# A change to a kernel

A Trainium2 kernel in Tile for eight cores. Each change is traced through the code before it is run; then its result is given, and at the end why.

## The inputs

From the reference program:

~~~python
D_MODEL = 1024
BATCH = 1
SEQ = 1024
DEPTH = 2
GROUP_WIDTH = D_MODEL // 2
D_MIX = 3 * GROUP_WIDTH
BLOCK = 128
RMS_EPS = 1e-6
NEG_INF = -1e30
MLA_HEADS = 8
MLA_NOPE_DIM = 64
MLA_ROPE_DIM = 32
MLA_QK_DIM = MLA_NOPE_DIM + MLA_ROPE_DIM
MLA_V_DIM = 64
MLA_Q_LORA = 256
MLA_KV_LORA = 128
ROPE_THETA = 10000.0
CONV_DIM = GROUP_WIDTH
CONV_WIDTH = 3
SWA_HEADS = 8
SWA_KV_HEADS = 2
SWA_GROUP = SWA_HEADS // SWA_KV_HEADS
SWA_HEAD_DIM = 64
SWA_WINDOW = 128
IN_SPLITS = (
    MLA_Q_LORA, MLA_KV_LORA, MLA_ROPE_DIM, GROUP_WIDTH,
    CONV_DIM, CONV_DIM, CONV_DIM, GROUP_WIDTH,
    SWA_HEADS * SWA_HEAD_DIM, SWA_KV_HEADS * SWA_HEAD_DIM,
    SWA_KV_HEADS * SWA_HEAD_DIM, GROUP_WIDTH,
)
IN_COLS = sum(IN_SPLITS)
kernel_name = "hymba_mla_shortconv_swa_hybrid"
_drawn_inputs = setup_float32
def setup_float32(seed: int = 0) -> dict:
    key = jax.random.key(0)
    ks = jax.random.split(key, 14)
    f32 = jnp.float32
    def nrm(k, shape, scale):
        return jax.random.normal(k, shape, f32) * scale
    def gain(k, n):
        return 1.0 + 0.02 * jax.random.normal(k, (DEPTH, n), f32)
    return {
        "x": jax.random.normal(ks[0], (BATCH, SEQ, D_MODEL), f32),
        "norm_g": gain(ks[1], D_MODEL),
        "w_in": nrm(ks[2], (DEPTH, D_MODEL, IN_COLS), D_MODEL ** -0.5),
        "mla_q_a_norm": gain(ks[3], MLA_Q_LORA),
        "mla_w_qb": nrm(ks[4], (DEPTH, MLA_Q_LORA, MLA_HEADS * MLA_QK_DIM), MLA_Q_LORA ** -0.5),
        "mla_kv_a_norm": gain(ks[5], MLA_KV_LORA),
        "mla_w_kvb": nrm(ks[6], (DEPTH, MLA_KV_LORA, MLA_HEADS * (MLA_NOPE_DIM + MLA_V_DIM)), MLA_KV_LORA ** -0.5),
        "mla_q_norm": gain(ks[7], MLA_QK_DIM),
        "mla_k_norm": gain(ks[8], MLA_QK_DIM),
        "conv_w": nrm(ks[9], (DEPTH, CONV_WIDTH, CONV_DIM), CONV_WIDTH ** -0.5),
        "swa_q_norm": gain(ks[10], SWA_HEAD_DIM),
        "swa_k_norm": gain(ks[11], SWA_HEAD_DIM),
        "swa_sinks": nrm(ks[12], (DEPTH, SWA_HEADS), 0.5),
        "w_out": nrm(ks[13], (DEPTH, D_MIX, D_MODEL), D_MIX ** -0.5),
    }
def setup_float32(seed=0):
    import zlib
    import numpy as np
    out = dict(_drawn_inputs(seed))
    spreads = {}
    factors = {'norm_g': 2.693,
     'mla_q_a_norm': 8.0,
     'mla_kv_a_norm': 8.0,
     'mla_q_norm': 8.0,
     'mla_k_norm': 8.0,
     'swa_q_norm': 8.0,
     'swa_k_norm': 8.0,
     'swa_sinks': 200.0}
    for name, (base, spread) in spreads.items():
        noise = np.random.default_rng([zlib.crc32(name.encode()), seed]).standard_normal(out[name].shape)
        drawn = base * np.exp(spread * noise) if base else spread * noise
        out[name] = __import__('jax').numpy.asarray(drawn.astype(out[name].dtype))
    for name, factor in factors.items():
        out[name] = (out[name] * factor).astype(out[name].dtype)
    return out
def setup_inputs():
    return {k: jnp.asarray(v).astype(jnp.bfloat16) for k, v in setup_float32(0).items()}
~~~

## The kernel

This version passes the check below. Parts that the changes do not touch are left out, as marked.

~~~python
import numpy as np
import ml_dtypes
import concourse.bass as bass
import concourse.tile as tile
from concourse import mybir
from concourse.libnrt import PhysicalAddress, get_dma_mask_from_physical, logical_to_physical_core_id
from concourse.kernels.custom_comms.operand import DstId, remote_transfer
A = mybir.AluOpType
F = mybir.ActivationFunctionType
BF = mybir.dt.bfloat16
H = mybir.dt.float16
F32 = mybir.dt.float32
X = mybir.AxisListType.X
POOL = mybir.EngineType.Pool
GROUPS = [list(range(8))]
# ... lines 16 to 20 left out
def _tables():
# ... lines 22 to 29 left out
    t["c128"] = np.concatenate([eye, blk, m, m.T], axis=1).astype(bf16)
# ... lines 31 to 34 left out
    bias = np.zeros((4, 128, 4, 256), np.float32)
    for first in range(2):
        for p in range(2):
            for s in range(4):
                h = (s % 2) * 2 + s // 2
                v = valid & ((kk >= 128) | (first == 0))
                bias[first * 2 + p, :, s] = np.where(v, -slopes[p * 4 + h] * dist, NEG)
    t["bias"] = bias.reshape(4 * 128, 1024).astype(bf16)
# ... lines 43 to 46 left out
    t["rope"] = np.concatenate([co, co, -si, si, flag], axis=1).astype(np.float32)
# ... lines 48 to 50 left out
def kernel(tc, ins, outs):
    nc = tc.nc
    T = _tables()
    D = {n: nc.inline_tensor(v, name="tab_" + n) for n, v in T.items()}
    out = outs[0][0]
    x_in = ins["x"][0]
    w_in, w_out = ins["w_in"], ins["w_out"]
    pid = nc.sync.partition_id()
    par = pid % 2
    vpid = nc.vector.partition_id()
    from contextlib import ExitStack
    with ExitStack() as es:
        cp = es.enter_context(tc.sbuf_pool(name="const", bufs=1))
        wp = es.enter_context(tc.sbuf_pool(name="w", bufs=1))
        ap_ = es.enter_context(tc.sbuf_pool(name="act", bufs=1))
        sp = es.enter_context(tc.sbuf_pool(name="small", bufs=2))
        pp = es.enter_context(tc.psum_pool(name="ps", bufs=1))
        nc.scalar.preload_act_table_set("natural_log_exp_and_others")
        def psF(shape, dt=F32):
            return pp.tile(shape, dt, name="psF", tag="F", bufs=8)
        x_bf = ap_.tile([128, 1024], BF, name="x_bf")
        nc.sync.dma_start(out=x_bf[:], in_=x_in)
        gx = cp.tile([128, 2, 1024], BF, name="gx")
        nc.scalar.dma_start(out=gx[:, 0, :], in_=ins["norm_g"][0:1, :].to_broadcast([128, 1024]))
        S_ = K()
        S_.ga = cp.tile([128, 6], BF, name="ga")
        nc.scalar.dma_start(out=S_.ga[:, 0:4], in_=ins["mla_q_a_norm"].rearrange("l (c p) -> p (l c)", p=128))
        nc.scalar.dma_start(out=S_.ga[:, 4:6], in_=ins["mla_kv_a_norm"].rearrange("l p -> p l"))
        c128 = cp.tile([128, 4, 128], BF, name="c128")
        nc.scalar.dma_start(out=c128[:].rearrange("p a b -> p (a b)"), in_=D["c128"][:, :])
# ... lines 81 to 85 left out
        onec = cp.tile([128, 1], BF, name="onec")
        nc.vector.memset(onec[:], 1.0)
        rope = cp.tile([128, 65], F32, name="rope")
        flag = rope[:, 64:65]
        bias = [cp.tile([128, 4, 256], BF, name=f"bias{b}") for b in range(2)]
        W = [K(), K()]
        prev_dma = []
        def wload(out, in_, eng=None):
            d = (eng or nc.sync).dma_start(out=out, in_=in_)
            if len(prev_dma) >= 4:
                tc.add_manual_dep(d.ins, prev_dma[-4].ins.name,
# ... lines 97 to 100 left out
        def load_weights(l, part):
            w = W[l]
            win = w_in[l].rearrange("(k p) n -> p k n", p=128)
            if part == 0:
                w.lat = wp.tile([128, 8, 416], BF, name=f"wlat{l}")
                w.qb = wp.tile([128, 2, 768], BF, name=f"wqb{l}")
                w.kvb = wp.tile([128, 1024], BF, name=f"wkvb{l}")
                for i in range(4):
                    wload(w.lat[:, 2 * i:2 * i + 2], win[:, 2 * i:2 * i + 2, 0:416])
                wload(w.kvb[:], ins["mla_w_kvb"][l])
                wload(w.qb[:], ins["mla_w_qb"][l].rearrange("(k p) n -> p k n", p=128))
            elif part == 1:
                w.sq = wp.tile([128, 8, 256], BF, name=f"wsq{l}", tag="wsq")
                w.skv = wp.tile([128, 8, 2, 64], BF, name=f"wskv{l}", tag="wskv")
                w.sg = wp.tile([128, 8, 256], BF, name=f"wsg{l}", tag="wsg")
                w.c = wp.tile([128, 8, 4, 256], BF, name=f"wc{l}", tag="wc")
                w.gm = wp.tile([128, 8, 512], BF, name=f"wgm{l}", tag="wgm", bufs=1)
                def half(dst, col):
                    for i in range(2):
                        wload(dst[:, 4 * i:4 * i + 4], win[:, 4 * i:4 * i + 4, bass.ds(col + par * 256, 256)])
                def ld_gm():
                    for i in range(4):
                        wload(w.gm[:, 2 * i:2 * i + 2], win[:, 2 * i:2 * i + 2, 416:928])
# ... lines 124 to 131 stand in the diff
                ld_gm()
                half(w.c[:, :, 3, :], 928 + 3 * 512)
                half(w.c[:, :, 1, :], 928 + 512)
            else:
                w.o = wp.tile([128, 8, 1024], BF, name=f"wo{l}", tag="wo", bufs=2)
                wo = w_out[l].rearrange("(c p) n -> p c n", p=128)
                wod = w_out[l].rearrange("(c q p) n -> p c q n", p=128, q=2)
                for i in range(2):
                    for q in range(2):
# ... lines 141 to 147 stand in the diff
            S_.gc = cp.tile([64, 2, 2], BF, name="gc")
# ... lines 149 to 167 stand in the diff
            nc.vector.tensor_copy(out=gaf[:, :, 2], in_=S_.ga[:, 4:6])
            for l in range(2):
                W[l].glf = gaf[:, l, :]
        def prep_small():
            sc = float(96 ** -0.5)
            g = nc.gpsimd
            cc, ss_ = rope[:, 0:32], rope[:, 32:64]
            gqf = cp.tile([128, 2, 32], F32, name="gqf")
            g.tensor_scalar(out=gqf[:], in0=S_.gq[:], scalar1=sc, scalar2=None, op0=A.mult)
            T4 = cp.tile([128, 2, 4, 32], F32, name="T4")
            for l in range(2):
                for i, src in ((0, gqf), (2, S_.gk)):
# ... lines 180 to 185 stand in the diff
            g.tensor_scalar(out=gcf[:], in0=S_.gc[:, :, 0], scalar1=sc, scalar2=None, op0=A.mult)
            g.tensor_tensor(out=gcol[0:64, :], in0=gcf[:], in1=S_.gc[:, :, 1], op=A.mult)
            gsw = cp.tile([128, 2], F32, name="gsw_")
            g.tensor_scalar(out=gsw[:], in0=S_.gs[:, :, 0], scalar1=0.125, scalar2=None, op0=A.mult)
            gsw2 = cp.tile([128, 2], F32, name="gsw2")
            g.tensor_tensor(out=gsw2[:], in0=gsw[:], in1=S_.gs[:, :, 1], op=A.mult)
            nsink = cp.tile([128, 2, 4], F32, name="nsink")
            for l in range(2):
                g.tensor_scalar(out=nsink[:, l, :].rearrange("p (h m) -> p h m", h=2),
                                in0=S_.sink[:, l, :].rearrange("p (m h) -> p h m", h=2), scalar1=-1.0, scalar2=None,
                                op0=A.mult)
            cwf = cp.tile([128, 2, 2, 3], F32, name="cwf")
# ... lines 198 to 204 stand in the diff
                w.cwf = cwf[:, l]
        def prep_diag(l):
            w = W[l]
            w.dg = cp.tile([128, 2, 3, 128], H, name=f"dg{l}")
            for m in range(2):
                for j in range(3):
                    nc.gpsimd.tensor_scalar(out=w.dg[:, m, j, :], in0=ident16[:], scalar1=w.cwf[:, m, j:j + 1],
                                            scalar2=None, op0=A.mult)
        def load_bias():
            bidx = (7 - pid) // 6
            nc.sync.dma_start(out=bias[1][:].rearrange("p a b -> p (a b)"), in_=D["bias"][bass.ds(par * 128, 128), :])
# ... lines 216 to 223 stand in the diff
        load_weights(1, 0)
        load_weights(1, 1)
        load_weights(1, 2)
        def rsqrt(out_, in_, scale, bias_ap):
            t = sp.tile(list(in_.shape), F32, name="rs_t", tag=f"rs{in_.shape[-1]}")
            nc.scalar.activation(out=t[:], in_=in_, func=F.Ln, bias=bias_ap, scale=scale)
            nc.scalar.activation(out=out_, in_=t[:], func=F.Exp, scale=-0.5)
        def arms():
            for arm in tc.SwitchCoreId([POOL], n=512):
                me = arm.logical % 8
                base = arm.logical - me
# ... lines 235 to 237 left out
                yield me, target, arm
# ... lines 239 to 242 left out
        def pair_send(name, dst, dst_slot, src_of):
            with tc.collective(replica_groups=GROUPS, shared_outs=[dst[:]], sems=1, stream="pair",
                               alternate_barrier_sems=True) as cc:
                for me, target, arm in arms():
                    tr = []
                    for d in range(2):
                        pa, mask = target((me & ~1) | d)
                        mask &= 0x00FF if d == (me & 1) else 0xFF00
                        assert mask.bit_count() == 8
                        tr.append(remote_transfer(dst_ids=[DstId(rid=pa.rid, pnc=pa.pnc)], dma_engine_mask=mask,
                                                  remote_sem=cc.sems[0].sem, src=src_of(d), dst=dst_slot(me & 1)))
                    cc.remote_dma_fused(tr)
                cc.wait_inc(cc.sems[0], 16, acquire=[dst[:]], expected_ns=2500)
        def one_send(dst, src, to, stream, wide=False):
            with tc.collective(replica_groups=GROUPS, shared_outs=[dst[:]], sems=1, stream=stream,
                               alternate_barrier_sems=True) as cc:
                for me, target, arm in arms():
                    pa, mask = target(to(me))
                    assert not wide or mask.bit_count() == 16
                    cc.remote_dma_fused([remote_transfer(
                        dst_ids=[DstId(rid=pa.rid, pnc=pa.pnc)], dma_engine_mask=mask if wide else low8(mask),
                        remote_sem=cc.sems[0].sem, src=src[:], dst=dst[:])])
                cc.wait_inc(cc.sems[0], 16 if wide else 8, acquire=[dst[:]], expected_ns=2500)
        def chip(dst, src, **pat):
            with tc.collective(replica_groups=GROUPS, shared_outs=[dst[:]], sems=1, stream="chip",
# ... lines 268 to 284 stand in the diff
        nc.vector.memset(kTm[96:97, :], 1.0)
        tpar = nc.tensor.partition_id() % 2
# ... lines 287 to 300 stand in the diff
            g = ap_.tile(shape, H, name=name, tag=name)
            nc.vector.tensor_tensor(out=g[:], in0=xc[:], in1=s[:], op=A.mult)
            return g
        warm = cp.tile([128, 512], H, name="warm")
        nc.vector.memset(warm[:], 0.0)
        def heat(n):
            pw = psF([128, 512])
# ... lines 308 to 327 stand in the diff
            nc.vector.tensor_scalar(out=hr[0][:], in0=xgf[:, 0:512], scalar1=r[:], scalar2=None, op0=A.mult)
            nc.scalar.activation(out=hr[1][:], in_=xgf[:, 512:1024], func=F.Copy, scale=r[:])
            hown = ap_.tile([128, 8, 128], H, name="hown", tag="hown")
            for n in range(2):
                pt = psF([128, 4, 128], H)
# ... lines 333 to 343 left out
            else:
                xg = wp.tile([128, 8, 2, 512], BF, name="xg", tag="wo", bufs=2)
            pl = psF([128, 3, 128])
            pm = psF([128, 64])
# ... lines 348 to 356 left out
            lsq = ap_.tile([128, 3, 128], BF, name="lsq", tag="lsq")
            nc.scalar.activation(out=lsq[:], in_=pl[:], func=F.Square)
            lat = ap_.tile([128, 3, 128], H, name="lat", tag="lat")
            for m in (2, 0, 1):
                nc.vector.tensor_scalar(out=lat[:, m, :], in0=pl[:, m, :], scalar1=w.glf[:, m:m + 1], scalar2=None,
                                        op0=A.mult)
# ... lines 363 to 368 stand in the diff
            pkvs = [psF([128, 4, 128]) for n in range(2)]
            for n in range(2):
                nc.tensor.matmul(pkvs[n][:], lhsT=lat[:, 2, :], rhs=w.kvb[:, n * 512:(n + 1) * 512],
                                 start=True, stop=True)
            pqs = []
            for n in range(2):
                pq = psF([128, 4, 96])
                for m in range(2):
# ... lines 377 to 382 stand in the diff
            nc.vector.tensor_scalar(out=eq[:], in0=mkr[:, 32:33], scalar1=EPS / 256, scalar2=EPS * EPS, op0=A.mult,
                                    op1=A.add)
            rkv = sp.tile([128, 1], F32, name="rkv")
            rsqrt(rkv[:], mkr[:, 33:34], 1.0 / 128, epst[:])
            kr2 = sp.tile([128, 32], F32, name="kr2")
            skr = sp.tile([128, 1], F32, name="skr")
            nc.scalar.activation(out=kr2[:], in_=mkr[:, 0:32], func=F.Square, accum_out=skr[:])
            sqk = ap_.tile([128, 8, 64], F32, name="sqk", tag="sqk")
            for n in range(2):
                nc.scalar.activation(out=sqk[:, 4 * n:4 * n + 4], in_=pkvs[n][:, :, 0:64], func=F.Square, scale=rkv[:])
            sqq = ap_.tile([128, 8, 96], F32, name="sqq", tag="sqq")
            for n in range(2):
                nc.scalar.activation(out=sqq[:, 4 * n:4 * n + 4], in_=pqs[n][:], func=F.Square)
            for n in range(2):
                nc.scalar.activation(out=qkv_s[:, 4 * n:4 * n + 4, 192:256], in_=pkvs[n][:, :, 64:128], func=F.Copy,
                                     scale=rkv[:])
            kt = sp.tile([128, 32], F32, name="kt")
            ku = sp.tile([128, 32], F32, name="ku")
            nc.vector.tensor_tensor(out=kt[:], in0=mkr[:, 0:32], in1=w.k1, op=A.mult)
            nc.vector.tensor_tensor(out=ku[:, 0:16], in0=mkr[:, 16:32], in1=w.k2[:, 0:16], op=A.mult)
            nc.vector.tensor_tensor(out=ku[:, 16:32], in0=mkr[:, 0:16], in1=w.k2[:, 16:32], op=A.mult)
            nc.vector.tensor_tensor(out=kt[:], in0=kt[:], in1=ku[:], op=A.add)
            ek = sp.tile([128, 1], F32, name="ek")
            nc.vector.tensor_scalar(out=ek[:], in0=skr[:], scalar1=1.0 / 96, scalar2=EPS, op0=A.mult, op1=A.add)
            q1 = ap_.tile([128, 8, 32], F32, name="q1", tag="q1")
            q2 = ap_.tile([128, 8, 32], F32, name="q2", tag="q2")
            st = sp.tile([128, 16], F32, name="st")
            def qrope(n):
                hs = slice(4 * n, 4 * n + 4)
                nc.vector.tensor_tensor(out=q1[:, hs], in0=pqs[n][:, :, 64:96],
                                        in1=w.t1.unsqueeze(1).to_broadcast([128, 4, 32]), op=A.mult)
                nc.vector.tensor_tensor(out=q2[:, hs, 0:16], in0=pqs[n][:, :, 80:96],
                                        in1=w.t2[:, 0:16].unsqueeze(1).to_broadcast([128, 4, 16]), op=A.mult)
                nc.vector.tensor_tensor(out=q2[:, hs, 16:32], in0=pqs[n][:, :, 64:80],
                                        in1=w.t2[:, 16:32].unsqueeze(1).to_broadcast([128, 4, 16]), op=A.mult)
            qrope(0)
            nc.vector.tensor_reduce(out=st[:, 8:16], in_=sqk[:], axis=X, op=A.add)
            rk = sp.tile([128, 8], F32, name="rk")
            rsqrt(rk[:], st[:, 8:16], 1.0 / 96, ek[:])
            qrope(1)
            nc.vector.tensor_reduce(out=st[:, 0:8], in_=sqq[:], axis=X, op=A.add)
            rq = sp.tile([128, 8], F32, name="rq")
            rsqrt(rq[:], st[:, 0:8], 1.0 / 96, eq[:])
            rkk = sp.tile([128, 8], F32, name="rkk")
            nc.vector.tensor_scalar(out=rkk[:], in0=rk[:], scalar1=rkv[:], scalar2=None, op0=A.mult)
            for n in range(2):
                hs = slice(4 * n, 4 * n + 4)
                nc.vector.tensor_tensor(out=qkv_s[:, hs, 96:160], in0=pkvs[n][:, :, 0:64],
                                        in1=rkk[:, hs].unsqueeze(2).to_broadcast([128, 4, 64]), op=A.mult)
            nc.vector.tensor_tensor(out=qkv_s[:, :, 160:192], in0=kt[:].unsqueeze(1).to_broadcast([128, 8, 32]),
                                    in1=rk[:].unsqueeze(2).to_broadcast([128, 8, 32]), op=A.mult)
            nc.vector.tensor_tensor(out=q1[:], in0=q1[:], in1=q2[:], op=A.add)
            for n in range(2):
                hs = slice(4 * n, 4 * n + 4)
                nc.vector.tensor_tensor(out=qkv_s[:, hs, 0:64], in0=pqs[n][:, :, 0:64],
                                        in1=rq[:, hs].unsqueeze(2).to_broadcast([128, 4, 64]), op=A.mult)
            nc.vector.tensor_tensor(out=qkv_s[:, :, 64:96], in0=q1[:],
                                    in1=rq[:].unsqueeze(2).to_broadcast([128, 8, 32]), op=A.mult)
            qkv = ap_.tile([128, 8, 258], H, name="qkv", tag="qkv")
            chip(qkv, qkv_s, rearrange="R p S f -> S p R f")
            def proj_mm(pc, wt, ms=(0, 1)):
                for m in ms:
                    for k in range(8):
                        nc.tensor.matmul(pc[:, m], lhsT=wt[:, k, m * 128:(m + 1) * 128], rhs=h2[:, :, k, :],
                                         start=(k == 0), stop=(k == 7))
            def ptile():
                return psF([128, 2, 2, 128])
            def fl(pc):
                return pc[:].rearrange("p m b c -> p m (b c)")
            yoc = ap_.tile([128, 2, 2, 128], BF, name="yoc", tag="yoc")
            yos = ap_.tile([128, 2, 2, 128], H, name="yos", tag="yos")
            SW = {}
            def swa1(b):
                nms = sp.tile([128, 4], F32, name="nms")
                pss = [psF([128, 2, 256]) for i in range(2)]
                for i in range(2):
                    nc.tensor.matmul(pss[i][:], lhsT=ident, rhs=bias[b][:, 2 * i:2 * i + 2, :], start=True, stop=False)
# ... lines 460 to 464 left out
                for i in range(2):
                    ps = pss[i]
                    nc.vector.tensor_reduce(out=nms[:, 2 * i:2 * i + 2], in_=ps[:], axis=X, op=A.max, negate=True)
                nc.vector.tensor_tensor(out=nms[:], in0=nms[:], in1=w.nsink, op=A.min)
                tmp = sp.tile([128, 4], F32, name="tmps")
                nc.vector.tensor_tensor(out=tmp[:], in0=nms[:], in1=w.nsink, op=A.subtract)
                SW[b] = (pss, nms, tmp)
            def swaexp(b):
                pss, nms, tmp = SW[b]
                ls = sp.tile([128, 4], F32, name="ls")
                p = ap_.tile([128, 4, 256], H, name="pswa", tag="pswa")
                for hh in range(4):
                    nc.scalar.activation(out=p[:, hh, :], in_=pss[hh // 2][:, hh % 2, :], func=F.Exp,
                                         bias=nms[:, hh:hh + 1], accum_out=ls[:, hh:hh + 1])
                es_ = sp.tile([128, 4], F32, name="es_")
                nc.scalar.activation(out=es_[:], in_=tmp[:], func=F.Exp)
                SW[b] = (p, ls, es_)
            def swa1b(b):
                p, ls, es_ = SW[b]
                nc.vector.tensor_tensor(out=ls[:], in0=ls[:], in1=es_[:], op=A.add)
                rls = sp.tile([128, 4], F32, name="rls")
                nc.vector.reciprocal(out=rls[:], in_=ls[:])
                dl = ap_.tile([128, 4, 128], H, name="dl", tag="dl")
                for s in range(4):
                    nc.vector.tensor_scalar(out=dl[:, s, :], in0=ident16[:], scalar1=rls[:, s:s + 1], scalar2=None,
                                            op0=A.mult)
                SW[b] = (p, dl)
            def swa2(b):
                p, dl = SW[b]
                pTs_ = ap_.tile([128, 8, 128], H, name="pTs_", tag="pTs_")
                for g in range(2):
                    pt = psF([128, 4, 128])
# ... lines 497 to 504 left out
            def swa3(b):
                pTs_ = SW[b]
                po = psF([128, 2, 128])
                for hi in range(2):
                    for m in range(2):
                        for kb in range(2):
                            nc.tensor.matmul(po[64 * hi:64 * hi + 64, m, :], lhsT=vS[:, b + kb, :],
                                             rhs=pTs_[:, 2 * (2 * hi + m) + kb, :], start=(kb == 0), stop=(kb == 1))
                SW[b] = po
            def swa4(b):
# ... lines 515 to 520 stand in the diff
                                 rhs=h2[:, :, k, :], start=(k == 0), stop=(k == 7))
            ssk = ap_.tile([64, 256], BF, name="ssk", tag="ssk")
            nc.scalar.activation(out=ssk[:], in_=pk[0:64, 0:256], func=F.Square)
            pv = psF([128, 2, 64])
            for b in range(2):
# ... lines 526 to 529 left out
            ha = ap_.tile([128, 196], H, name="ha", tag="ha")
            vS = ap_.tile([128, 3, 64], H, name="vS", tag="vS")
            nc.scalar.copy(out=vS[:, 1:3, :], in_=pv[:])
            nc.scalar.copy(out=ha[:, 128:192], in_=pv[:, 1, :])
# ... lines 534 to 536 left out
            for hf in range(2):
                nc.vector.tensor_tensor(out=kT[64 * hf:64 * hf + 64, 128:384], in0=pk[0:64, 0:256], in1=rsk[:],
                                        op=A.mult)
            nc.vector.tensor_copy(out=ha[:, 0:128], in_=kT[:, 256:384])
            psq = ptile()
            proj_mm(psq, w.sq)
            ssq = ap_.tile([128, 2, 256], BF, name="ssq", tag="ssq")
            nc.scalar.activation(out=ssq[:], in_=fl(psq), func=F.Square)
            U = ap_.tile([128, 2, 260], H, name="U", tag="U")
            pc2 = ptile()
            proj_mm(pc2, w.c[:, :, 2, :])
            pmq = psF([128, 2, 256])
            nc.tensor.matmul(pmq[:], lhsT=blk, rhs=ssq[:], start=True, stop=True)
            rsq_ = ap_.tile([128, 2, 256], F32, name="rsq_", tag="rsq_")
            rsqrt(rsq_[:].rearrange("p a b -> p (a b)"), pmq[:].rearrange("p a b -> p (a b)"), 1.0, epst[:])
            qT2 = ap_.tile([128, 2, 2, 128], H, name="qT2", tag="qT2")
            nc.vector.scalar_tensor_tensor(out=qT2[:].rearrange("p a b c -> p a (b c)"), in0=fl(psq), scalar=w.gsw,
# ... lines 554 to 568 stand in the diff
            def tr(dst, c0, b0):
                for b in range(b0, b0 + 4):
                    nc.tensor.transpose(dst[0:96, b * 128:(b + 1) * 128], qkv[:, b, c0:c0 + 96], ident16[:])
            def ev(dst, src, hf, g):
                cs = slice(hf * 512, (hf + 1) * 512)
                if g == "q":
                    nc.vector.tensor_scalar(out=dst[0:96, cs], in0=src[0:96, cs], scalar1=w.gcol, scalar2=None,
                                            op0=A.mult)
                elif hf:
                    nc.vector.tensor_copy(out=dst[0:96, cs], in_=src[0:96, cs])
                else:
                    nc.scalar.copy(out=dst[0:96, cs], in_=src[0:96, cs])
            tr(ptk, 96, 0)
            tr(ptk, 96, 4)
            tr(ptq, 0, 4)
            tr(ptq, 0, 0)
            ev(kTm, ptk, 0, "k")
# ... lines 586 to 591 stand in the diff
                two = t >= 2
                nm = sp.tile([128, 2], H, name="nm", bufs=4)
                nm2 = sp.tile([128, 2, 2], F32, name="nm2") if two else None
                nms_[t] = nm
                for i in range(2):
                    qb = 2 * t + i
                    d0 = qb * 128
                    for kh in range(1 + two):
                        a = kh * 512
                        n = min(d0 + 128, a + 512) - a
                        ps = psF([128, 512])
                        if d0 > a:
                            e = min(d0 - a, 512)
                            nc.tensor.matmul(ps[:, 0:e], lhsT=qT[0:96, d0:d0 + 128], rhs=kTm[0:96, a:a + e],
                                             start=True, stop=True)
                        if d0 - a < 512:
                            nc.tensor.matmul(ps[:, d0 - a:n], lhsT=ident, rhs=maskq, start=True, stop=False)
                            nc.tensor.matmul(ps[:, d0 - a:n], lhsT=qT[0:96, d0:d0 + 128], rhs=kTm[0:96, d0:d0 + 128],
                                             start=False, stop=True)
                        dst = nm2[:, kh, i:i + 1] if two else nm[:, i:i + 1]
                        nc.vector.tensor_reduce(out=dst, in_=ps[:, 0:n], axis=X, op=A.max, negate=True)
                if two:
                    nc.vector.tensor_tensor(out=nm[:], in0=nm2[:, 0, :], in1=nm2[:, 1, :], op=A.min)
            def aug(t):
                pn = psF([128, 512])
# ... lines 617 to 621 left out
            def sexp(t):
                for jp in range(t + 1):
                    ps = psF([128, 512])
                    last = jp == t
                    for u in range(2):
                        j = 2 * jp + u
                        kk_ = kTm[0:97, j * 128:(j + 1) * 128]
                        if not last:
                            nc.tensor.matmul(ps[:, u * 256:u * 256 + 256], lhsT=kk_, rhs=qT[0:97, t * 256:t * 256 + 256],
                                             start=True, stop=True)
                        else:
                            q0 = j * 128
                            nc.tensor.matmul(ps[:, u * 256:u * 256 + 128], lhsT=ident, rhs=maskt, start=True,
                                             stop=False)
                            nc.tensor.matmul(ps[:, u * 256:u * 256 + 128], lhsT=kk_, rhs=qT[0:97, q0:q0 + 128],
                                             start=False, stop=True)
                            if u == 0:
                                nc.tensor.matmul(ps[:, 128:256], lhsT=kk_, rhs=qT[0:97, q0 + 128:q0 + 256],
                                                 start=True, stop=True)
                    n = 384 if last else 512
                    pT = ap_.tile([128, 512], H, name="pT", tag="pT", bufs=8)
                    nc.scalar.activation(out=pT[:, 0:n], in_=ps[:, 0:n], func=F.Exp)
                    pTs[t, jp] = pT
            def pv_mm(t):
                po = psF([128, 2, 66])
# ... lines 647 to 652 left out
                rl = sp.tile([128, 2, 1], F32, name="rl")
                nc.vector.reciprocal(out=rl[:], in_=po[:, :, 64:65])
                nc.vector.tensor_tensor(out=o_s[:, 2 * t:2 * t + 2, :], in0=po[:, :, 0:64],
                                        in1=rl[:].to_broadcast([128, 2, 64]), op=A.mult)
            psg = ptile()
            pc3 = ptile()
# ... lines 659 to 662 left out
            proj_mm(pc3, w.c[:, :, 3, :], (0,))
# ... lines 664 to 666 left out
            proj_mm(pc3, w.c[:, :, 3, :], (1,))
# ... lines 668 to 670 left out
            cgx = gate_a(fl(pc3), [128, 2, 256])
            smax(0)
            aug(1)
            proj_mm(psg, w.sg, (0,))
            pv_mm(3)
            sexp(1)
            swa2(1)
            aug(0)
            proj_mm(psg, w.sg, (1,))
# ... lines 680 to 685 stand in the diff
                                    scalar1=flag, scalar2=None, op0=A.mult)
            swa1(0)
            pv_mm(1)
            swa3(1)
            sgx = gate_a(fl(psg), [128, 2, 256])
# ... lines 691 to 694 left out
            pc1 = ptile()
            proj_mm(pc1, w.c[:, :, 1, :])
            sgc = gate_c(cgx, cgs, [128, 2, 256], "sgc")
            swa1b(0)
            sgs = gate_b(sgx, [128, 2, 256])
            gb = ap_.tile([128, 2, 256], H, name="gb", tag="gb")
            nc.vector.tensor_tensor(out=gb[:], in0=fl(pc1), in1=sgc[:], op=A.mult)
            py = psF([128, 2, 256])
            for m in range(2):
# ... lines 704 to 734 stand in the diff
            for n in range(2):
                sl = slice(n * 512, (n + 1) * 512)
                nc.scalar.copy(out=oth[:, sl], in_=pps[n][:])
            one_send(prt, oth, lambda me: me ^ 1, "pair", wide=True)
            pt = psF([128, 4, 128], H)
            for i in range(4):
                nc.tensor.transpose(pt[:, i, :], ym[:, i * 128:(i + 1) * 128], ident16[:])
            ymT = ap_.tile([128, 4, 128], H, name="ymT", tag="ymT")
            nc.vector.tensor_copy(out=ymT[:], in_=pt[:])
# ... lines 744 to 777 stand in the diff
~~~

## The check

Each version is built for the chip and then run in the instruction-level simulator with its race detector on. The run must end, and the outputs must be finite and agree with the reference within bounds. A version can fail by a data race, a semaphore race, a deadlock, NaN or inf, wrong values, a read of memory that it has not written, or a refusal by the build. The simulator fills memory that was never written with NaN and refuses most reads of bytes that still belong to an earlier tile. Tile gives a tile its slot at its first write; tiles of one tag take their slots in the order in which the code first writes them, while other ready work may be reordered; a deadlock over slots is found when the kernel is built. The race detector takes semaphore waits and drains, with what follows from them, as order. Queue order serves between TensorE's matmuls and transposes, except in the row-tile case below; on another engine it does not order a compute instruction's write after an earlier compute instruction's read, whatever the distance. It also counts as data races, when nothing orders them, two engines on one PSUM bank and 32-partition quadrant, reads included; two matmuls from different row tiles of one tiling mode into one bank and quadrant; and two Pool instructions in which different Q7 cores both read or both write the same 16 partitions, the cores being counted from each operand's start partition. A wait on an engine's compute instruction covers its earlier compute instructions. Most reads of SBUF or PSUM bytes last written under another tensor's name are refused, padding included.

## Change 1, to the kernel above

~~~diff
--- before.py
+++ after.py
@@ -124,8 +124,14 @@
                 wload(w.skv[:, :, 0, :], win[:, :, bass.ds(3488 + par * 64, 64)])
                 wload(w.skv[:, :, 1, :], win[:, :, bass.ds(3616 + par * 64, 64)])
                 half(w.sq, 2976)
+                if l == 0:
+                    next(smalls)
                 half(w.c[:, :, 2, :], 928 + 2 * 512)
+                if l == 0:
+                    next(smalls)
                 half(w.c[:, :, 0, :], 928)
+                if l == 0:
+                    next(smalls)
                 if l == 0:
                     load_bias()
                 half(w.sg, 3744)
@@ -141,7 +147,7 @@
                         wload(w.o[:, 2 * i + q], wod[:, bass.ds(2 + 2 * i + par, 1), q, :].rearrange("p c n -> p (c n)"))
                 for i in range(4):
                     wload(w.o[:, 4 + i], wo[:, i])
-        def load_small():
+        def small_dmas():
             e = nc.sync
             S_.gq = cp.tile([128, 2, 32], BF, name="gq")
             S_.gk = cp.tile([128, 2, 32], BF, name="gk")
@@ -149,19 +155,25 @@
             S_.cw = cp.tile([128, 2, 2, 3], BF, name="cw")
             S_.gs = cp.tile([128, 2, 2], BF, name="gs")
             S_.sink = cp.tile([128, 2, 4], BF, name="sink")
+            e.dma_start(out=rope[:], in_=D["rope"][bass.ds(pid * 128, 128), :])
             e.dma_start(out=S_.gq[:], in_=ins["mla_q_norm"][:, 64:96].unsqueeze(0).to_broadcast([128, 2, 32]))
             e.dma_start(out=S_.gk[:], in_=ins["mla_k_norm"][:, 64:96].unsqueeze(0).to_broadcast([128, 2, 32]))
-            e.dma_start(out=S_.gc[:, :, 0], in_=ins["mla_q_norm"][:, 0:64].rearrange("l p -> p l"))
-            e.dma_start(out=S_.gc[:, :, 1], in_=ins["mla_k_norm"][:, 0:64].rearrange("l p -> p l"))
+            yield
             for h in range(2):
                 e.dma_start(out=S_.gs[64 * h:64 * h + 64, :, 0], in_=ins["swa_q_norm"].rearrange("l p -> p l"))
                 e.dma_start(out=S_.gs[64 * h:64 * h + 64, :, 1], in_=ins["swa_k_norm"].rearrange("l p -> p l"))
+            yield
+            e.dma_start(out=S_.gc[:, :, 0], in_=ins["mla_q_norm"][:, 0:64].rearrange("l p -> p l"))
+            e.dma_start(out=S_.gc[:, :, 1], in_=ins["mla_k_norm"][:, 0:64].rearrange("l p -> p l"))
             e.dma_start(out=S_.sink[:], in_=ins["swa_sinks"][:, bass.ds(par * 4, 4)].unsqueeze(0)
                         .to_broadcast([128, 2, 4]))
+            yield
             for l in range(2):
                 for m in range(2):
                     e.dma_start(out=S_.cw[:, l, m, :],
                                 in_=ins["conv_w"][l][:, bass.ds(m * 128 + par * 256, 128)].rearrange("j p -> p j"))
+            yield
+        smalls = small_dmas()
         def prep_lat():
             gaf = cp.tile([128, 2, 3], F32, name="gaf")
             nc.vector.tensor_copy(out=gaf[:, :, 0:2], in_=S_.ga[:, 0:4].rearrange("p (l c) -> p l c", l=2))
@@ -180,6 +192,11 @@
                     g.tensor_tensor(out=T4[:, l, i, :], in0=src[:, l, :], in1=cc, op=A.mult)
                     g.tensor_tensor(out=T4[:, l, i + 1, 0:16], in0=src[:, l, 16:32], in1=ss_[:, 0:16], op=A.mult)
                     g.tensor_tensor(out=T4[:, l, i + 1, 16:32], in0=src[:, l, 0:16], in1=ss_[:, 16:32], op=A.mult)
+            for l in range(2):
+                W[l].t1, W[l].t2, W[l].k1, W[l].k2 = (T4[:, l, i, :] for i in range(4))
+        def prep_small2():
+            sc = float(96 ** -0.5)
+            g = nc.gpsimd
             gcol = cp.tile([96, 2], F32, name="gcol")
             g.memset(gcol[64:96, :], 1.0)
             gcf = cp.tile([64, 2], F32, name="gcf")
@@ -198,7 +215,6 @@
             g.tensor_copy(out=cwf[:], in_=S_.cw[:])
             for l in range(2):
                 w = W[l]
-                w.t1, w.t2, w.k1, w.k2 = (T4[:, l, i, :] for i in range(4))
                 w.gcol = gcol[:, l:l + 1]
                 w.gsw = gsw2[:, l:l + 1]
                 w.nsink = nsink[:, l, :]
@@ -216,8 +232,7 @@
             nc.sync.dma_start(out=bias[0][:].rearrange("p a b -> p (a b)"),
                               in_=D["bias"][bass.ds((bidx * 2 + par) * 128, 128), :])
         load_weights(0, 0)
-        nc.sync.dma_start(out=rope[:], in_=D["rope"][bass.ds(pid * 128, 128), :])
-        load_small()
+        next(smalls)
         load_weights(0, 1)
         load_weights(0, 2)
         nc.sync.dma_start(out=gx[:, 1, :], in_=ins["norm_g"][1:2, :].to_broadcast([128, 1024]))
@@ -268,17 +283,6 @@
                                alternate_barrier_sems=True) as cc:
                 n = cc.remote_dma_broadcast_einops(dst[:], src[:], remote_sem=cc.sems[0], **pat)
                 cc.wait_inc(cc.sems[0], n, acquire=[dst[:]])
-        def gate(ps, shape, name):
-            xc = ap_.tile(shape, H, name="gxc", tag="gxc", bufs=2)
-            nc.vector.tensor_scalar(out=xc[:], in0=ps, scalar1=-40.0, scalar2=None, op0=A.max)
-            t = ap_.tile(shape, F32, name="gt", tag="gt", bufs=1)
-            nc.scalar.activation(out=t[:], in_=xc[:], func=F.Exp, scale=-1.0)
-            nc.scalar.activation(out=t[:], in_=t[:], func=F.Ln, bias=1.0)
-            s = ap_.tile(shape, H, name="gs16", tag="gs16", bufs=1)
-            nc.scalar.activation(out=s[:], in_=t[:], func=F.Exp, scale=-1.0)
-            g = ap_.tile(shape, H, name=name, tag=name)
-            nc.vector.tensor_tensor(out=g[:], in0=xc[:], in1=s[:], op=A.mult)
-            return g
         qkv_s = ap_.tile([128, 8, 258], H, name="qkv_s")
         nc.vector.memset(qkv_s[:, :, 256:258], 1.0)
         kTm = ap_.tile([128, 1024], H, name="kTm")
@@ -287,14 +291,14 @@
         E_ = mybir.EngineType
         es.enter_context(tc.manual_schedule(engines={E_.PE, E_.Activation, E_.DVE, E_.Pool}))
         def gate_a(ps, shape):
-            xc = ap_.tile(shape, H, name="gxc", tag="gxc", bufs=2)
+            xc = ap_.tile(shape, H, name="gxc", tag="gxc", bufs=3)
             nc.vector.tensor_scalar(out=xc[:], in0=ps, scalar1=-40.0, scalar2=None, op0=A.max)
             return xc
         def gate_b(xc, shape):
             t = ap_.tile(shape, F32, name="gt", tag="gt", bufs=1)
             nc.scalar.activation(out=t[:], in_=xc[:], func=F.Exp, scale=-1.0)
             nc.scalar.activation(out=t[:], in_=t[:], func=F.Ln, bias=1.0)
-            s = ap_.tile(shape, H, name="gs16", tag="gs16", bufs=1)
+            s = ap_.tile(shape, H, name="gs16", tag="gs16", bufs=2)
             nc.scalar.activation(out=s[:], in_=t[:], func=F.Exp, scale=-1.0)
             return s
         def gate_c(xc, s, shape, name):
@@ -308,20 +312,20 @@
             for _ in range(n):
                 nc.tensor.matmul(pw[:], lhsT=warm[:, 0:128], rhs=warm[:], start=True, stop=True)
         heat(8)
-        x_cur = [x_bf[:, 0:512], x_bf[:, 512:1024]]
+        x_cur = x_bf
         for l in range(2):
             w = W[l]
-            ss = sp.tile([128, 2], F32, name="ss")
+            ss = sp.tile([128, 3], F32, name="ss")
             if l == 0:
                 xgf = ap_.tile([128, 1024], F32, name="xgf", tag="xgf")
+            for i, (a, b) in enumerate(((0, 512), (512, 768), (768, 1024))):
+                junk = ap_.tile([128, 512], BF, name="junk", tag="junk")
+                nc.scalar.activation(out=junk[:, 0:b - a], in_=x_cur[:, a:b], func=F.Square, accum_out=ss[:, i:i + 1])
             for n in range(2):
                 sl = slice(n * 512, (n + 1) * 512)
-                junk = ap_.tile([128, 512], BF, name="junk", tag="junk")
-                nc.scalar.activation(out=junk[:], in_=x_cur[n], func=F.Square, accum_out=ss[:, n:n + 1])
-                if l == 0 or n == 1:
-                    nc.vector.tensor_tensor(out=xgf[:, sl], in0=x_cur[n], in1=gx[:, l, sl], op=A.mult)
+                nc.vector.tensor_tensor(out=xgf[:, sl], in0=x_cur[:, sl], in1=gx[:, l, sl], op=A.mult)
             sst = sp.tile([128, 1], F32, name="sst")
-            nc.vector.tensor_tensor(out=sst[:], in0=ss[:, 0:1], in1=ss[:, 1:2], op=A.add)
+            nc.vector.tensor_reduce(out=sst[:], in_=ss[:], axis=X, op=A.add)
             r = sp.tile([128, 1], F32, name="r")
             rsqrt(r[:], sst[:], 1.0 / 1024, epst[:])
             hr = [ap_.tile([128, 512], H, name=f"hr{n}", tag=f"hr{n}") for n in range(2)]
@@ -363,6 +367,11 @@
             def gm_mm(a, b):
                 for k in range(a, b):
                     nc.tensor.matmul(pg[:], lhsT=hown[:, k, :], rhs=w.gm[:, k, :], start=(k == 0), stop=(k == 7))
+            if l == 1:
+                pg = psF([128, 512])
+                gm_mm(0, 3)
+            else:
+                heat(2)
             nc.tensor.matmul(pm[:, 33:34], lhsT=lsq[:, 2, :], rhs=onec[:], start=True, stop=True)
             nc.tensor.matmul(pm[:, 32:33], lhsT=lsq[:, 0, :], rhs=onec[:], start=True, stop=False)
             nc.tensor.matmul(pm[:, 32:33], lhsT=lsq[:, 1, :], rhs=onec[:], start=False, stop=True)
@@ -377,6 +386,10 @@
                     nc.tensor.matmul(pq[:], lhsT=lat[:, m, :], rhs=w.qb[:, m, n * 384:(n + 1) * 384],
                                      start=(m == 0), stop=(m == 1))
                 pqs.append(pq)
+            if l == 1:
+                gm_mm(3, 8)
+            else:
+                heat(5)
             mkr = sp.tile([128, 34], F32, name="mkr")
             nc.vector.tensor_copy(out=mkr[:], in_=pm[:, 0:34])
             eq = sp.tile([128, 1], F32, name="eq")
@@ -515,6 +528,8 @@
                 po = SW[b]
                 nc.vector.tensor_tensor(out=yos[:, b], in0=po[:], in1=gsw[:, :, b * 128:(b + 1) * 128],
                                         op=A.mult)
+            if l == 0:
+                prep_small2()
             pk = psF([128, 512])
             for k in range(8):
                 nc.tensor.matmul(pk[0:64, 0:256].rearrange("p (a b) -> p a b", a=2), lhsT=w.skv[:, k, 0, :],
@@ -554,15 +569,6 @@
                                            in1=rsq_[:], op0=A.mult, op1=A.mult)
             csb = ap_.tile([128, 2, 256], H, name="csb", tag="csb")
             nc.scalar.copy(out=csb[:], in_=fl(pc2))
-            pc0 = ptile()
-            proj_mm(pc0, w.c[:, :, 0, :])
-            nc.vector.tensor_tensor(out=U[:, :, 2:258], in0=fl(pc0), in1=csb[:], op=A.mult)
-            nc.vector.tensor_copy(out=ha[:, 192:196].rearrange("p (a b) -> p a b", a=2), in_=U[:, :, 256:258])
-            hl = ap_.tile([128, 196], H, name="hl", tag="hl")
-            one_send(hl, ha, lambda me: (me + 2) % 8, "pair")
-            prep_diag(l)
-            if l == 1:
-                nc.gpsimd.memset(xg[:], 0.0)
             qT = ap_.tile([128, 1024], H, name="qT", tag="qT")
             ptq = psF([128, 1024], H)
             ptk = psF([128, 1024], H)
@@ -586,6 +592,16 @@
             ev(kTm, ptk, 1, "k")
             ev(qT, ptq, 1, "q")
             ev(qT, ptq, 0, "q")
+            pc0 = ptile()
+            proj_mm(pc0, w.c[:, :, 0, :])
+            nc.vector.tensor_tensor(out=U[:, :, 2:258], in0=fl(pc0), in1=csb[:], op=A.mult)
+            nc.vector.tensor_copy(out=ha[:, 192:196].rearrange("p (a b) -> p a b", a=2), in_=U[:, :, 256:258])
+            hl = ap_.tile([128, 196], H, name="hl", tag="hl")
+            one_send(hl, ha, lambda me: (me + 2) % 8, "pair")
+            prep_diag(l)
+            if l == 1:
+                nc.gpsimd.memset(xg[:], 0.0)
+                gmx = gate_a(pg[:], [128, 512])
             o_s = ap_.tile([128, 8, 64], H, name="o_s", tag="o_s")
             nms_ = {}
             def smax(t):
@@ -680,6 +696,9 @@
             pv_mm(2)
             sexp(0)
             cgs = gate_b(cgx, [128, 2, 256])
+            if l == 1:
+                gms = gate_b(gmx, [128, 512])
+                gm = gate_c(gmx, gms, [128, 512], "gm")
             nc.vector.tensor_copy(out=kT[:, 0:128], in_=hl[:, 0:128])
             nc.vector.tensor_copy(out=vS[:, 0, :], in_=hl[:, 128:192])
             nc.vector.tensor_scalar(out=U[:, :, 0:2], in0=hl[:, 192:196].rearrange("p (a b) -> p a b", a=2),
@@ -704,31 +723,31 @@
                 for j in range(3):
                     nc.tensor.matmul(py[:, m, :], lhsT=w.dg[:, m, j, :], rhs=U[:, m, j:j + 256], start=(j == 0),
                                      stop=(j == 2))
-            pg = psF([128, 512])
-            gm_mm(0, 4)
+            if l == 0:
+                pg = psF([128, 512])
+                gm_mm(0, 8)
+                gmx = gate_a(pg[:], [128, 512])
             swa2(0)
-            gm_mm(4, 8)
             for m in range(2):
                 nc.vector.tensor_tensor(out=yoc[:, :, m, :], in0=py[:, m, :].rearrange("p (b c) -> p b c", b=2),
                                         in1=gb[:, m, :].rearrange("p (b c) -> p b c", b=2), op=A.mult)
             gsw = gate_c(sgx, sgs, [128, 2, 256], "gswa")
             swa4(1)
-            gmx = gate_a(pg[:], [128, 512])
+            if l == 0:
+                gms = gate_b(gmx, [128, 512])
+                gm = gate_c(gmx, gms, [128, 512], "gm")
             swa3(0)
             swa4(0)
-            gms = gate_b(gmx, [128, 512])
-            gm = gate_c(gmx, gms, [128, 512], "gm")
             ym = ap_.tile([128, 512], H, name="ym", tag="ym")
             nc.vector.tensor_tensor(out=ym[:], in0=o_r[:].rearrange("p a b -> p (a b)"), in1=gm[:], op=A.mult)
             prt = ap_.tile([128, 1024], H, name="prt", tag="prt")
             oth = ap_.tile([128, 1024], H, name="oth", tag="oth")
             pps = [psF([128, 512]) for n in range(2)]
-            pos = [psF([128, 512]) for n in range(2)]
             def g_mm(ps, who, n, cs):
                 sl = slice(n * 512, (n + 1) * 512)
                 for c in cs:
                     nc.tensor.matmul(ps[n][:], lhsT=(yoc, yos)[c // 2][:, bass.ds(who, 1), c % 2, :].rearrange("p a b -> p (a b)"),
-                                     rhs=w.o[:, c, sl], start=(c == 0), stop=(c == 3 and ps is pps))
+                                     rhs=w.o[:, c, sl], start=(c == 0), stop=(c == 3))
             for cs in ((0, 1), (2, 3)):
                 for n in range(2):
                     g_mm(pps, 1 - tpar, n, cs)
@@ -744,34 +763,34 @@
             xr = ap_.tile([128, 1024], F32, name="xr", tag="xr")
             for n in range(2):
                 sl = slice(n * 512, (n + 1) * 512)
-                nc.vector.tensor_tensor(out=xr[:, sl], in0=x_cur[n], in1=prt[:, sl], op=A.add)
+                nc.vector.tensor_tensor(out=xr[:, sl], in0=x_cur[:, sl], in1=prt[:, sl], op=A.add)
             x_new = ap_.tile([128, 1024], F32 if l == 0 else BF, name=f"x_new{l}", tag="x_new")
-            for n in range(2):
-                sl = slice(n * 512, (n + 1) * 512)
-                g_mm(pos, tpar, n, (0, 1, 2, 3))
-                for c in range(4):
-                    nc.tensor.matmul(pos[n][:], lhsT=ymT[:, c, :], rhs=w.o[:, 4 + c, sl], start=False, stop=(c == 3))
-                nc.vector.tensor_tensor(out=x_new[:, sl], in0=pos[n][:], in1=xr[:, sl], op=A.add)
-                if l == 0 and n == 0:
-                    xgf = ap_.tile([128, 1024], F32, name="xgf", tag="xgf")
-                    nc.vector.tensor_tensor(out=xgf[:, sl], in0=x_new[:, sl], in1=gx[:, 1, sl], op=A.mult)
+            if l == 0:
+                xgf = ap_.tile([128, 1024], F32, name="xgf", tag="xgf")
+            for (a, b) in ((0, 512), (512, 768), (768, 1024)):
+                po_ = psF([128, 512])
+                for c in range(8):
+                    lhs = ((yoc, yos)[c // 2][:, bass.ds(tpar, 1), c % 2, :].rearrange("p a b -> p (a b)") if c < 4
+                           else ymT[:, c - 4, :])
+                    nc.tensor.matmul(po_[:, 0:b - a], lhsT=lhs, rhs=w.o[:, c, a:b], start=(c == 0), stop=(c == 7))
+                nc.vector.tensor_tensor(out=x_new[:, a:b], in0=po_[:, 0:b - a], in1=xr[:, a:b], op=A.add)
             if l == 1:
-                with tc.collective(replica_groups=GROUPS, shared_outs=[xg[:]], sems=2, stream="fin",
-                                   alternate_barrier_sems=True) as cc:
-                    for n in range(2):
+                for n in range(2):
+                    with tc.collective(replica_groups=GROUPS, shared_outs=[xg[:, :, n, :]], sems=1, stream=f"fin{n}",
+                                       alternate_barrier_sems=True) as cc:
                         sl = slice(n * 512, (n + 1) * 512)
                         for me, target, arm in arms():
                             pa, mask = target(0)
                             cc.remote_dma_fused([remote_transfer(
                                 dst_ids=[DstId(rid=pa.rid, pnc=pa.pnc)], dma_engine_mask=mask,
-                                remote_sem=cc.sems[n].sem, src=x_new[:, sl], dst=xg[:, me, n, :])])
+                                remote_sem=cc.sems[0].sem, src=x_new[:, sl], dst=xg[:, me, n, :])])
                             if me == 0:
                                 tot = 0
                                 for r2 in range(8):
                                     ps_ = logical_to_physical_core_id(arm.logical + r2, arm.node_id_4, trn_type="TRN2")
                                     tot += get_dma_mask_from_physical(ps_, arm.pa.phys).bit_count()
-                                cc.wait_inc(cc.sems[n], tot, acquire=[xg[:, :, n, :]])
+                                cc.wait_inc(cc.sems[0], tot, acquire=[xg[:, :, n, :]])
                 for n in range(2):
                     sl = slice(n * 512, (n + 1) * 512)
                     nc.sync.dma_start(out=out[:, sl].rearrange("(r p) d -> p r d", p=128), in_=xg[:, :, n, :])
-            x_cur = [x_new[:, 0:512], x_new[:, 512:1024]]
+            x_cur = x_new
~~~

### Trace

1. Hunks in order.
 - `load_weights`: three `next(smalls)` when `l == 0`, between the sync-queue weight loads.
 - `load_small` becomes generator `small_dmas`, four `yield`s; the rope DMA moves into it.
 - `prep_small` is cut: T4 and `t1..k2` stay, the rest becomes `prep_small2`.
 - Top level: `next(smalls)` replaces the rope DMA and `load_small()`.
 - `gate` removed; `gxc` 2 to 3 slots; `gs16` 1 to 2.
 - Layer head: `x_cur` is one tile, `ss` is [128,3], the sum is a `tensor_reduce`.
 - `pg` (tag F) and `gm_mm` move early for `l == 1`; `heat(2)` and `heat(5)` for `l == 0`.
 - `prep_small2()` before `pk`; the `pc0`/`one_send` block moves below the evictions, followed by `gmx` for `l == 1`.
 - `gms`/`gm` early for `l == 1`, late for `l == 0`; `pos` becomes three `po_`.
 - The final collective becomes two, streams `fin0` and `fin1`.

2. Generator trips. Call 1, after `load_weights(0, 0)`, creates all the tiles and loads rope, gq, gk. Calls 2, 3, 4 inside `load_weights(0, 1)` load gs; then gc and sink; then cw. Four yields meet four calls, so no `StopIteration` and no unissued DMA. `smalls` is assigned before the first call of `load_weights`, and layer 1 does not call it. Every tile that the old `load_small` filled is still filled.

3. Are the prepared names set before use? `prep_small` reads gq, gk and rope, all from call 1, and sets `t1..k2` for `qrope`, `kt` and `ku`. Its call is in a left-out line, which the change does not alter. `prep_small2` sets `gcol`, `gsw`, `nsink`, `cwf`. First readers by code order: `w.gsw` in `qT2`, `w.gcol` in `ev(qT, ...)`, `w.cwf` in `prep_diag`, `w.nsink` in `swa1`. All stand after `if l == 0: prep_small2()`, and both layers' views are set there. `sc` and `g` are redefined; `cc`, `ss_` are not used in the new function.

4. `prep_small2` now follows `chip(qkv, qkv_s)` in Pool order. Could Pool wait on something that needs `gsw`? `chip` needs `qkv_s` from each core, and its inputs come from pm, pqs, pkvs and `t1..k2`, none from `prep_small2`. Only `qT2` and later work waits for Pool. The Pool operands are SBUF only: gcol, gcf, gsw, gsw2, nsink, cwf and the loaded gc, gs, sink, cw. `gcol[64:96]` and `gcol[0:64]` are disjoint partitions, and gcf is written and read from partition 0, so each core reads its own share. No cycle.

5. Layer head. `(0,512),(512,768),(768,1024)` cover 1024 columns and fill ss columns 0, 1, 2. Each `junk` view is as wide as its input. `tensor_reduce(out=sst, in_=ss, axis=X, op=add)` is F32 throughout, sums three written columns, and equals the old sum. In layer 0 `x_cur[:, a:b]` is `x_bf`; in layer 1 it is the F32 `x_new0`. `xgf` for layer 1 is now created at the end of layer 0 and first written at the layer 1 head, both halves, before `hr` reads it. The earlier xgf was last read by layer 0's `hr`, so its slot is free.

6. Tag F, 8 banks, layer 1. Could the long-lived `pg` starve the tag? At the MLA part pl, pm, pg, pkvs×2, pqs×2 make 7. pl, pm, pkvs and pqs are read out by ACT and DVE instructions before `pk` in code order. Then pg, pk, pv, a possible tile in left-out lines 526 to 529, psq, pc2, pmq make 7, and ptk, first written before ptq, is the eighth. ptq needs one release: pk is read by `kT[...]`, whose line precedes ptq and depends on nothing later. psq is freed by `qT2`, pc2 by `csb`, pmq by `rsqrt`. pc0 follows with the same tiles long readable. `gmx = gate_a(pg[:], ...)` frees pg before the attention's score tiles. Every release lies earlier in code than the write that needs it, so the in-order queues make progress.

7. Layer 0's heats: pl, pm, pw, pkvs×2, pqs×2 and the second pw make 8 even with nothing freed, and pl and the first pw do free. Repeated matmuls into one pw have queue order on TensorE. `pw` is never read.

8. The split `pg` group in layer 1: `gm_mm(0, 3)` gives `start` at k=0, `gm_mm(3, 8)` gives `stop` at k=7. Between them matmuls start groups in pm, pkvs and pqs. The Trainium skill, PSUM page, says that first_mm clears the bits of the whole bank in the quadrants written. pg is a separate [128,512] F32 tile, a full 2 KiB bank, so its bits stay set. The closure reads `pg` at call time and it is assigned before each call. `hown` is written in the layer head.

9. Does the early use of `W[1].gm` close a cycle? Tag `wgm` has one slot; its layer 1 load waits for layer 0's `gm_mm(0, 8)`, which precedes all of layer 1 on TensorE. The sync loads before it (skv, sq, c2, c0, sg) wait for layer 0 matmuls and, through `wload`, for earlier weight loads. Nothing in that chain waits for layer 1 matmuls. It costs a stall, no deadlock.

10. Gate slots. Layer 1 order: gmx, cgx, sgx in three gxc slots. gs16: cgs, gms, then sgs. The third needs cgs or gms freed; `gate_c(gmx, gms)` is earlier in DVE order and needs neither sgs nor sgx. Layer 0: cgs, sgs, gms; `sgc = gate_c(cgx, cgs, ...)` frees cgs before gms. `gt` has one slot, written and read within each `gate_b` on ACT. Growth is 1 KiB for each tag; the total cannot be formed.

11. Moved `pc0` block. csb, w.c0 and h2 are ready earlier. U columns 2:258 and `ha[:, 192:196]` are still written before `one_send`, and `hl` is read later. kT supplies `ha[:, 0:128]`, vS's source supplies 128:192, so 196 columns are covered. Stream "pair" keeps its collective order on every core. `gmx` trails on DVE and `xg`'s memset still needs only wo0's slot, released in layer 0.

12. Output matmuls. For each span c runs 0..7: 0..3 from yoc/yos, 4..7 from ymT, start at 0, stop at 7, the same eight terms as before. `po_[:, 0:b - a]` is 512, 256, 256 columns and `xr` spans match. `g_mm` now serves only pps, so `stop=(c == 3)` agrees. `gm` is formed before `ym` in both layers. Layer 1's `x_new` takes the slot of layer 0's after `xr` has read it.

13. Final collectives. `fin0` sends `x_new[:, 0:512]` to `xg[:, me, 0, :]`, `fin1` the other half; each has one semaphore and waits for `tot` in the arm of `me == 0`. Could increments mix? Each collective takes its own `cc.sems[0]` under its own stream, so fin1's writes do not feed fin0's wait. Could core 0's wait for fin0 block fin1 senders for ever? fin0's senders need x_new's first half and core 0's readiness, issued before that wait; then core 0 enters fin1. The memset precedes both as a write to the shared halves. Acquired and shared regions match, and each out DMA reads its own half. How a sliced `shared_outs` is handled internally is unseen.

14. Weighing. No step leaves a fault. The riskiest new access is the TensorE write to `pg` held across layer 1's projections; it is closed by `gmx = gate_a(pg[:], [128, 512])` before the score tiles and by pk's release ahead of ptq. The two final streams are next, with separate semaphores. The forecast is that the version passes.

Verdict before the run: it passes the check (chance of passing: 81 in 100).

### Result

The version passed the check.

## Why change 1 passed

A near version deadlocked:

~~~text
concourse.bass_interp.DeadlockException: Deadlock detected!
Tile gs16_4184 (needed by I-4185, InstActivation from kernel.py::302) is waiting for a slot of tag 'gs16' (without tag= or offset=, a tile's tag is its name) of pool 'act' (bufs=1); all of that tag's slots are held by gs16_4179.
If the tiles on a line above must be live at the same time, raise bufs= for their tag or give some of them another tag.
Core 0, ins I-4187, InstTensorTensor from kernel.py::306 deadlocked waiting for instruction I-4185, InstActivation from kernel.py::302 to complete in instruction I-4187
[cut]
~~~

From that version to this one:

~~~diff
--- before.py
+++ after.py
@@ -299,5 +299,5 @@
             nc.scalar.activation(out=t[:], in_=xc[:], func=F.Exp, scale=-1.0)
             nc.scalar.activation(out=t[:], in_=t[:], func=F.Ln, bias=1.0)
-            s = ap_.tile(shape, H, name="gs16", tag="gs16", bufs=1)
+            s = ap_.tile(shape, H, name="gs16", tag="gs16", bufs=2)
             nc.scalar.activation(out=s[:], in_=t[:], func=F.Exp, scale=-1.0)
             return s
~~~

The tight place is layer 1, between the lines `cgs = gate_b(cgx, [128, 2, 256])` and `sgc = gate_c(cgx, cgs, [128, 2, 256], "sgc")`. The change puts `gms = gate_b(gmx, [128, 512])` and `gm = gate_c(gmx, gms, [128, 512], "gm")` between them, so cgs and gms are live together.

With `bufs=1` the last activation of `gate_b` for gms needs the slot that cgs holds. Only sgc's read of cgs ends that hold. `manual_schedule` lists DVE and Activation, so their written order stands, and sgc comes after gm on DVE. gm needs gms, and the circle closes.

The near version's message fits: `gs16_4184`, needed by I-4185, waits while `gs16_4179` holds the only slot, and I-4187, a TensorTensor in `gate_c`, waits for I-4185. The message does not give the kernel's names; gs16_4179 is likely cgs, gs16_4184 gms and I-4187 gm.

`tag="gs16", bufs=2` gives gms its own slot. gm then runs, sgc follows, and both slots are free before `sgs = gate_b(sgx, [128, 2, 256])`. Before the change gms came after sgc and gsw in both layers, so one slot served. The rule, that a slot is taken at first write and a tag's tiles come in code order, is Tile's; the message shows the wait for the slot at the activation that first writes the tile.

On a chip. No chip run of this version is shown, and a pass in the simulator leaves that open.

The trace in hindsight. The forecast was right. Step 10 decided it: it lists "cgs, gms, then sgs" and closes on gm's place in DVE order, though it does not say that one slot would have locked.

Step 13 is false where it treats "core 0's wait" as a stop: "issued before that wait; then core 0 enters fin1". By default `cc.wait_inc` executes nothing and holds no engine; the later accesses to `xg[:, :, n, :]`, here the out DMAs, wait.

Step 3 rests on the left-out call of `prep_small`, step 6 on left-out lines for a possible tile, and step 13 leaves the handling of a sliced `shared_outs` open. The pass settles these for the simulator only. Step 14 ranks `pg` riskiest, while the near version broke at gs16.

To carry over. When a manually scheduled change moves one producer and consumer pair in between another pair of the same tag, count the tiles of that tag that are live together, and check that each slot's releasing read does not stand behind a reader of the tile that waits for the slot.
